# A change to a kernel

A Trainium2 kernel in Tile. Each change is traced through the code before it is run; then its result is given, and at the end why.

## The inputs

From the reference program:

~~~python
D_MODEL = 1024
BATCH = 1
SEQ = 256
DEPTH = 2
DIFF_QK_DIM = 64
DIFF_V_DIM = 2 * DIFF_QK_DIM
N_DIFF_HEADS = (D_MODEL // 2) // DIFF_V_DIM
DIFF_WIDTH = N_DIFF_HEADS * DIFF_V_DIM
SG_GROUP_DIM = 128
N_SG_GROUPS = (D_MODEL // 2) // SG_GROUP_DIM
SG_WIDTH = N_SG_GROUPS * SG_GROUP_DIM
MIX_WIDTH = DIFF_WIDTH + SG_WIDTH
CHUNK = 128
QK_COLS = N_DIFF_HEADS * 2 * DIFF_QK_DIM
IN_COLS = 2 * QK_COLS + DIFF_WIDTH + 2 * SG_WIDTH
ROPE_THETA = 10000.0
Q_BLOCK = 128
N_EXPERT_GROUPS = 4
EXPERTS_PER_GROUP = 8
N_EXPERTS = N_EXPERT_GROUPS * EXPERTS_PER_GROUP
TOP_K_IN_GROUP = 2
D_EXPERT = 512
DEEPNORM_ALPHA = (2.0 * DEPTH) ** 0.25
DEEPNORM_BETA = (8.0 * DEPTH) ** -0.25
LN_EPS = 1e-5
ADA_SCALE = 0.1
kernel_name = "hymba_diffattn_sgmlp_hmoe_deepnorm"
~~~

The reference program's inputs, by name, type and shape:

~~~text
x: float32 [1, 256, 1024]
c: float32 [1, 1024]
w_ada: float32 [2, 1024, 6144]
b_ada: float32 [2, 6144]
w_in: float32 [2, 1024, 2560]
lambda_q1: float32 [2, 64]
lambda_k1: float32 [2, 64]
lambda_q2: float32 [2, 64]
lambda_k2: float32 [2, 64]
subln_g: float32 [2, 128]
sg_ln_g: float32 [2, 4, 128]
sg_ln_b: float32 [2, 4, 128]
w_spatial: float32 [2, 4, 128, 128]
b_spatial: float32 [2, 4, 128]
w_out: float32 [2, 1024, 1024]
ln1_g: float32 [2, 1024]
ln1_b: float32 [2, 1024]
w_group: float32 [2, 1024, 4]
b_group: float32 [2, 4]
w_router: float32 [2, 4, 1024, 8]
b_router: float32 [2, 4, 8]
w_gate: float32 [2, 32, 1024, 512]
w_up: float32 [2, 32, 1024, 512]
w_down: float32 [2, 32, 512, 1024]
ln2_g: float32 [2, 1024]
ln2_b: float32 [2, 1024]
~~~

## The kernel

This version passes the check below. Parts that the changes do not touch are left out, as marked.

~~~python
import math
from contextlib import ExitStack
import concourse.bass as bass
import concourse.tile as tile
from concourse import mybir
from concourse._compat import with_exitstack
F32 = mybir.dt.float32
BF16 = mybir.dt.bfloat16
I32 = mybir.dt.int32
AF = mybir.ActivationFunctionType
ALU = mybir.AluOpType
AX = mybir.AxisListType
PSUM = bass.MemoryType.PSUM
P = 128
SLOTS = 64
RING = 16
UNCOND = 4
EPS = 1e-5
LNEXP = "natural_log_exp_and_others"
OFF = 1024.0
@with_exitstack
def kernel_body(
# ... lines 23 to 28 left out
):
    nc = tc.nc
    V, S, G, T = nc.vector, nc.scalar, nc.gpsimd, nc.tensor
    L = w_in.shape[0]
    D = x.shape[2]
    NT = x.shape[1]
    NTC = NT // P
    KD = D // P
    DE = w_gate.shape[3]
    KF = DE // P
    NE = w_gate.shape[1]
    NG = w_group.shape[2]
    EG = NE // NG
    NQ = NE // 4
    H = 4
    ALPHA = (2.0 * L) ** 0.25
    HALF = D // 2
    ctx.enter_context(tc.manual_schedule())
    ring = ctx.enter_context(tc.tile_pool(name="ring", bufs=1))
    const = ctx.enter_context(tc.tile_pool(name="const", bufs=1))
    small = ctx.enter_context(tc.tile_pool(name="small", bufs=2))
    rows = ctx.enter_context(tc.tile_pool(name="rows", bufs=2))
    pa = ctx.enter_context(tc.tile_pool(name="pa", bufs=2, space=PSUM))
    py = ctx.enter_context(tc.tile_pool(name="py", bufs=4, space=PSUM))
    pm = ctx.enter_context(tc.tile_pool(name="pm", bufs=2, space=PSUM))
    stream = []
    def add(key, src):
        stream.append((key, src))
    def add_k(keys_srcs):
        for hf in range(2):
            for key, w in keys_srcs:
                add(key + (hf,), w.rearrange("(p k) f -> p k f", k=KD)[:, 4 * hf:4 * hf + 4, :])
    def add_ada(l, qs):
        add_k([(("ada", l, q), w_ada[l][:, q * 512:(q + 1) * 512]) for q in qs])
    def add_in(l, secs):
        for s in secs:
            add_k([(("in", l, s), w_in[l][:, s * 512:(s + 1) * 512])])
    def add_out(l):
        for hf in (1, 0):
            for h in range(2):
                add(("out", l, h, hf), w_out[l][hf * 512:(hf + 1) * 512, h * 512:(h + 1) * 512]
                    .rearrange("(k p) f -> p k f", p=P))
    def add_experts(l):
        for e in range(0, NE, 2):
            for nm, w in (("gate", w_gate), ("up", w_up)):
                add_k([((nm, l, e + j), w[l, e + j]) for j in (0, 1)])
            for h in range(2):
                for j in (0, 1):
                    add(("down", l, e + j, h), w_down[l, e + j][:, h * 512:(h + 1) * 512]
                        .rearrange("(k p) f -> p k f", p=P))
    Q_, K_, V_, U_, VS_ = 0, 1, 2, 3, 4
# ... lines 80 to 95 left out
    slots = [ring.tile([P, 4 * 512], F32, tag=f"w{i}", name=f"w{i}") for i in range(RING)]
# ... lines 97 to 113 left out
    def done(*keys):
        done_keys.update(keys)
        while pos["done"] < len(stream) and stream[pos["done"]][0] in done_keys:
            held.pop(stream[pos["done"]][0])
            pos["done"] += 1
        pump()
    cT = const.tile([P, KD], F32, name="cT")
    nc.sync.dma_start(cT, c.rearrange("o (p k) -> (o p) k", k=KD))
    X = const.tile([P, NTC, KD, P], F32, name="X")
    hT = const.tile([P, KD, NT], F32, name="hT")
    def Xn(tci, half=None):
        v = X[:, tci] if half is None else X[:, tci, :, half * 64:(half + 1) * 64]
        return v.rearrange("t k p -> t p k")
    badac = const.tile([P, L, 6, KD], F32, name="badac")
    nc.sync.dma_start(badac, b_ada.rearrange("l (s p k) -> p l s k", s=6, k=KD))
    cos = const.tile([P, NTC, 32], F32, name="cos")
    nc.sync.dma_start(cos, rope_cos.rearrange("(c p) f -> p c f", p=P))
    sin = const.tile([P, NTC, 32], F32, name="sin")
    nc.sync.dma_start(sin, rope_sin.rearrange("(c p) f -> p c f", p=P))
    pump(6)
    for tci in range(NTC):
        nc.sync.dma_start(hT.rearrange("p k t -> p (k t)")[:, tci * D:(tci + 1) * D], x[0, tci * P:(tci + 1) * P, :])
    pump()
    ident = const.tile([P, P], F32, name="ident")
    G.memset(ident, 0.0)
    G.affine_select(ident, ident, pattern=[[-1, P]], base=0, channel_multiplier=1,
                    compare_op=ALU.not_equal, fill=1.0)
    identb = const.tile([P, P], BF16, name="identb")
    V.tensor_copy(identb, ident)
    maskb = const.tile([P, P], BF16, name="maskb")
    G.memset(maskb, 0.0)
    G.affine_select(maskb, maskb, pattern=[[-1, P]], base=0, channel_multiplier=1,
                    compare_op=ALU.is_ge, fill=-3.0e37)
    onesb = const.tile([P, P], BF16, name="onesb")
    G.memset(onesb, 1.0)
    upper = const.tile([P, P], BF16, name="upper")
    G.memset(upper, 1.0)
    G.affine_select(upper, upper, pattern=[[1, P]], base=0, channel_multiplier=-1,
                    compare_op=ALU.is_gt, fill=0.0)
    ones = const.tile([1, P], F32, name="ones")
    G.memset(ones, 1.0)
    iota = const.tile([P, SLOTS], F32, name="iota")
    G.iota(iota, pattern=[[1, SLOTS]], base=-int(OFF), channel_multiplier=0,
           allow_small_or_imprecise_dtypes=True)
    desc = const.tile([P, 8], F32, name="desc")
    G.iota(desc, pattern=[[-1, 8]], base=8, channel_multiplier=0, allow_small_or_imprecise_dtypes=True)
    onec = const.tile([P, 1], F32, name="onec")
    G.memset(onec, 1.0)
    dma = G.dma_start
    lncol = const.tile([P, 4, L, KD], F32, name="lncol")
    assert L == 2
    R_LN1G, R_LN1B, R_LN2G, R_LN2B, R_ADA, R_SG, R_BS, R_RT, NROW = 0, 2, 4, 6, 8, 12, 14, 15, 16
    rw3 = const.tile([P, D], BF16, name="rw3")
    pick3 = const.tile([P, 32], BF16, name="pick3")
    pick = const.tile([P, 32], F32, name="pick")
    V.tensor_tensor(pick, ident[:, 0:32], ident[:, 64:96], op=ALU.add)
    V.tensor_tensor(pick3, pick, ident[:, 96:128], op=ALU.add)
    four = const.tile([NROW, 4, 32], F32, name="four")
    V.tensor_copy(four, ident[0:NROW, 0:32].unsqueeze(1).to_broadcast([NROW, 4, 32]))
    rws = const.tile([NROW, 1], F32, name="rws")
    G.memset(rws, ALPHA)
    for r in (R_LN2G + L - 1, R_LN2B + L - 1):
        G.affine_select(rws, rws, pattern=[[0, 1]], base=-r, channel_multiplier=1,
                        compare_op=ALU.not_equal, fill=1.0)
    G.affine_select(rws, rws, pattern=[[0, 1]], base=R_ADA - 1, channel_multiplier=-1,
                    compare_op=ALU.is_ge, fill=1.0)
    sublnc = const.tile([P, L], F32, name="sublnc")
    selg = const.tile([P, 2], F32, name="selg")
    for i in range(2):
        V.tensor_tensor(selg[:, i:i + 1], ident[:, 64 * i:64 * i + 1], ident[:, 64 * i + 32:64 * i + 33], op=ALU.add)
    wrs = [const.tile([P, KD, NG + NE], F32, name=f"wr{l}") for l in range(L)]
    wTs = [const.tile([P, 4, P], F32, name=f"wT{l}") for l in range(L)]
    lam = const.tile([P, L], F32, name="lam")
    stage = {}
    def lam_init(l):
        return 0.8 - 0.6 * math.exp(-0.3 * l)
    def setup_loads(fp):
        rw = fp.tile([NROW, D], F32, tag="zu", name="rw")
# ... lines 192 to 205 left out
        lst = fp.tile([1, 4, L * 64], F32, tag="aT", name="lamst")
# ... lines 207 to 209 left out
        for l in range(L):
            wsp = fp.tile([P, 4, P], F32, tag="e", name=f"wsp{l}")
# ... lines 212 to 217 left out
        for l in range(L):
            st = fp.tile([P, 3 * P], F32, tag="aT", name=f"rst{l}")
# ... lines 220 to 225 left out
    def setup_compute():
        for l in range(L):
            wsp = stage.pop(("w", l))
            ps = pm.tile([P, 4, P], F32, tag="m", name=f"wTps{l}")
# ... lines 230 to 234 left out
        sm = const.tile([1, 2, L], F32, name="lamsm")
        V.tensor_reduce(sm, lst[:, 0::2, :].rearrange("o v (l f) -> o v l f", l=L), axis=AX.X, op=ALU.add)
        ex = const.tile([1, 2, L], F32, name="lamex")
        S.activation(ex, sm, AF.Exp)
        lr = const.tile([1, L], F32, name="lamrow")
# ... lines 240 to 242 left out
        ps = pm.tile([P, 512], F32, tag="m", name="lamps")
        T.matmul(ps[:, 0:L], ones, lr, start=True, stop=True)
        V.tensor_copy(lam, ps[:, 0:L])
    def split_rows(fp):
        rw = stage.pop("rw")
        V.tensor_scalar_mul(rw, rw, rws)
        for c0 in (0, 512):
            cs = slice(c0, c0 + 512)
            ps = pm.tile([P, 512], F32, tag="m", name="rwps")
# ... lines 252 to 254 left out
            r1 = fp.tile([P, 512], F32, tag="t2", name="rwr")
# ... lines 256 to 258 left out
            V.tensor_copy(rw3[96:P, cs], r1[96:P])
    def spread(ps, r, c0, n, start, stop):
        T.matmul(ps, pick3[:, r:r + 1].to_broadcast([P, ps.shape[0]]), rw3[:, c0:c0 + n], start=start, stop=stop)
    csl = const.tile([P, KD], F32, name="csl")
    S.activation(csl, cT, AF.Silu)
    csw = const.tile([P, KD, 32], F32, name="csw")
    V.tensor_copy(csw, csl.unsqueeze(2).to_broadcast([P, KD, 32]))
    S.preload_act_table_set(LNEXP)
    modc = const.tile([P, L, 4, KD], F32, name="modc")
    def ada_add(l, first, raw):
        src = 0 if first == 0 else 3
        V.tensor_tensor(modc[:, l, first:first + 2, :], raw, badac[:, l, src:src + 2, :], op=ALU.add)
    def ada_cols(l, first, base, pool):
        ps = pa.tile([P, 512], F32, tag="a", name=f"ada{l}_{base}")
# ... lines 273 to 278 left out
        r = pool.tile([P, 512], F32, tag="t2", name=f"adar{l}_{first}")
        S.copy(r, ps)
        raw = small.tile([P, 2, KD], F32, tag="adaraw", name=f"adaraw{l}_{first}")
        for k0 in (0, 4):
            tp = pm.tile([64, 4, 2, 2, 32], F32, tag="m", name="adaT")
# ... lines 284 to 289 left out
    def ada_cols_first(l, first, base, pool, x_in):
        raw = small.tile([P, 2, KD], F32, tag="adaraw", name=f"adaraw{l}_{first}")
        for q in range(4):
            ps = pa.tile([P, 512], F32, tag="a", name=f"ada{l}_{base}_{q}")
            for hf in range(2):
                w = held["ada", l, base + q, hf]
                for j in range(4):
                    T.matmul(ps[32 * j:32 * j + 32], csw[:, 4 * hf + j, :], w[:, j, :],
                             start=(hf == 0), stop=(hf == 1))
                done(("ada", l, base + q, hf))
            r = pool.tile([P, 512], F32, tag="t2", name=f"adar{l}_{first}_{q}")
            S.copy(r, ps)
            h = q % 2
            if q == 2:
                x_in()
            for k0 in (0, 4):
                tp = pm.tile([64, 4, 4, 32], F32, tag="m", name="adaT")
                for k in range(4):
                    T.transpose(tp[:, k].rearrange("p j c -> p (j c)"), r[:, k0 + k::KD], ident)
                V.tensor_reduce(raw[64 * h:64 * h + 64, q // 2, k0:k0 + 4], tp[:, :, :, 0], axis=AX.X, op=ALU.add)
        ada_add(l, first, raw)
    def gate_sum(l, base, which):
        ps = pa.tile([P, 512], F32, tag="a", name=f"gate{l}_{base}")
        for i in range(2):
            spread(ps[64 * i:64 * i + 32], R_ADA + 2 * l + which // 3, i * 512, 512, True, False)
        for k in range(0, KD, 2):
            for i in range(2):
                w = held["ada", l, base + i, k // 4]
                for j in range(2):
                    p0 = 64 * i + 32 * j
                    T.matmul(ps[p0:p0 + 32], csw[:, k + j, :], w[:, (k + j) % 4, :],
                             start=(k == 0 and j == 1), stop=(k == KD - 2))
            if k % 4 == 2:
                done(*[("ada", l, base + i, k // 4) for i in range(2)])
        return ps
    def gate_copy(l, which, ps, pool):
        r = pool.tile([P, 512], F32, tag="t2", name=f"gr{l}_{which}")
        S.copy(r, ps)
        return r
    def gate_finish(l, which, ps, pool, r=None):
        if r is None:
            r = gate_copy(l, which, ps, pool)
        full = rows.tile([P, D], F32, tag="row", name=f"gt{l}_{which}")
        for h in range(2):
            ps2 = pm.tile([P, 512], F32, tag="m", name="gtps")
            T.matmul(ps2, selg[:, h:h + 1].to_broadcast([P, P]), r, start=True, stop=True)
            S.activation(full[:, h * 512:(h + 1) * 512], ps2, AF.Identity, bias=onec)
        return full
    def rescale_step(h, r, op):
        ps = pm.tile([P, 512], F32, tag="m", name="rsps")
        spread(ps, r, h * 512, 512, True, True)
        for tci in range(NTC):
            V.tensor_tensor(Xn(tci, h), Xn(tci, h), ps.rearrange("t (p k) -> t p k", k=KD), op=op)
    def rescale(rg, rb):
        for h in range(2):
            rescale_step(h, rg, ALU.mult)
            rescale_step(h, rb, ALU.add)
    def affine_cols(l, sub):
        gc = small.tile([P, KD], F32, tag=f"gc{sub}", name=f"gc{l}_{sub}")
        bc = small.tile([P, KD], F32, tag=f"bc{sub}", name=f"bc{l}_{sub}")
        sh, sc = modc[:, l, 2 * sub, :], modc[:, l, 2 * sub + 1, :]
        V.tensor_scalar_add(gc, sc, 1.0)
        if sub == 0 and l == 0:
            V.tensor_copy(bc, sh)
            return gc, bc
        g, b = (lncol[:, 0, l], lncol[:, 1, l]) if sub else (lncol[:, 2, l - 1], lncol[:, 3, l - 1])
        V.tensor_tensor(bc, b, gc, op=ALU.mult)
        V.tensor_tensor(bc, bc, sh, op=ALU.add)
        V.tensor_tensor(gc, gc, g, op=ALU.mult)
        return gc, bc
    def rstd_of(dst, v, scale, shape, nm):
        ve = small.tile(shape, F32, tag="rs_v" + nm, name="rsv")
        V.tensor_scalar(ve, v, scale, EPS, op0=ALU.mult, op1=ALU.add)
        y = small.tile(shape, F32, tag="rs_y" + nm, name="rsy")
        S.activation(y, ve, AF.Ln)
        S.activation(y, y, AF.Exp, scale=-0.5)
        t = small.tile(shape, F32, tag="rs_t" + nm, name="rst")
        if shape[1] == 1:
            V.scalar_tensor_tensor(t, y, ve, y, op0=ALU.mult, op1=ALU.mult)
        else:
            V.tensor_tensor(t, y, y, op=ALU.mult)
            V.tensor_tensor(t, t, ve, op=ALU.mult)
        V.tensor_scalar(t, t, -0.5, 1.5, op0=ALU.mult, op1=ALU.add)
        V.tensor_tensor(dst, y, t, op=ALU.mult)
    def mean_rstd(st):
        mv = small.tile([P, 2], F32, tag="mv", name="mv")
        V.bn_aggr(mv, st)
        rs = small.tile([P, 1], F32, tag="rs", name="rs")
        rstd_of(rs, mv[:, 1:2], 1.0, [P, 1], "ln")
        return mv[:, 0:1], rs
    def normalise(tci):
        st = small.tile([P, 2, 6], F32, tag="bnst", name="bnst")
        flat = X[:, tci].rearrange("t k p -> t (k p)")
        for h in range(2):
            V.bn_stats(st[:, h, :], flat[:, h * 512:(h + 1) * 512])
        mu, rs = mean_rstd(st)
        V.tensor_scalar(flat, flat, mu, rs, op0=ALU.subtract, op1=ALU.mult)
    def normalise_psum(tci, ps):
        st = small.tile([P, 2, 6], F32, tag="bnst", name="bnst")
        for h in range(2):
            V.bn_stats(st[:, h, :], ps[h])
        mu, rs = mean_rstd(st)
        nm = small.tile([P, 1], F32, tag="nm", name="nm")
        V.scalar_tensor_tensor(nm, mu, -1.0, rs, op0=ALU.mult, op1=ALU.mult)
        S.activation(Xn(tci, 1), ps[1].rearrange("t (p k) -> t p k", k=KD), AF.Identity, scale=rs, bias=nm)
        V.tensor_scalar(Xn(tci, 0), ps[0].rearrange("t (p k) -> t p k", k=KD), mu, rs,
                        op0=ALU.subtract, op1=ALU.mult)
    def make_hT(gc, bc, tci):
        for kk in range(0, KD, 4):
            ps = pm.tile([P, 4, P], F32, tag="m", name="hTps")
            for k in range(4):
                T.transpose(ps[:, k, :], X[:, tci, kk + k, :], ident)
            for i in range(4):
                k = kk + i
                dst = hT[:, k, tci * P:(tci + 1) * P]
                if kk == 0:
                    V.tensor_scalar(dst, ps[:, i, :], gc[:, k:k + 1], bc[:, k:k + 1], op0=ALU.mult, op1=ALU.add)
                else:
                    S.activation(dst, ps[:, i, :], AF.Identity, scale=gc[:, k:k + 1], bias=bc[:, k:k + 1])
    def section(l, s, tci):
        ps = pa.tile([P, 512], F32, tag="a", name=f"sec{l}_{s}_{tci}")
        for k in range(KD):
            T.matmul(ps, hT[:, k, tci * P:(tci + 1) * P], held["in", l, s, k // 4][:, k % 4, :],
                     start=(k == 0), stop=(k == KD - 1))
            if tci == NTC - 1 and k % 4 == 3:
                done(("in", l, s, k // 4))
        return ps
    def mixing(l, fp, y_prev):
        gc, bc = affine_cols(l, 0)
        if l > 0:
            gsum1 = gate_sum(l, 4, 2)
            normalise_psum(0, y_prev[0])
        for tci in range(NTC):
            make_hT(gc, bc, tci)
            if tci == 0:
                if l > 0:
                    normalise_psum(1, y_prev[1])
# ... lines 427 to 432 left out
        qk = fp.tile([P, 2, H, NT], F32, tag="qk", name="qk")
        wT = wTs[l]
        rq = {}
        def rope(ps, which, tci):
            pv = ps.rearrange("t (m h f) -> t m h f", h=2, f=32)
            a = fp.tile([P, 8, 2, 32], F32, tag="t2", name="ropea")
            b = fp.tile([P, 8, 2, 32], F32, tag="t2", name="ropeb")
# ... lines 440 to 448 left out
        def qk_T(which, tci):
            a = rq.pop((which, tci))
            ps = pm.tile([P, H, P], F32, tag="m", name="qkTps")
            for h in range(H):
                T.transpose(ps[:, h, :], a[:, h * P:(h + 1) * P], ident)
            S.copy(qk[:, which, :, tci * P:(tci + 1) * P], ps)
        zv = fp.tile([P, NTC, 512], F32, tag="zv", name="zv")
        def vs_part(tci):
            ps = section(l, VS_, tci)
            S.activation(zv[:, tci, :], ps, AF.Gelu)
        def vs_norm():
            mv = small.tile([P, NTC, 4, 2], F32, tag="sgmv", name="sgmv")
            for tci in range(NTC):
                for g in range(4):
                    st = small.tile([P, 6], F32, tag="sgst", name="sgst")
                    V.bn_stats(st, zv[:, tci, g * P:(g + 1) * P])
                    V.bn_aggr(mv[:, tci, g, :], st)
            rs = small.tile([P, NTC, 4], F32, tag="sgrs", name="sgrs")
            rstd_of(rs.rearrange("p c g -> p (c g)"), mv[:, :, :, 1].rearrange("p c g -> p (c g)"), 1.0,
                    [P, NTC * 4], "sg")
            for tci in range(NTC):
                for g in range(4):
                    z = zv[:, tci, g * P:(g + 1) * P]
                    V.tensor_scalar(z, z, mv[:, tci, g, 0:1], rs[:, tci, g:g + 1], op0=ALU.subtract, op1=ALU.mult)
            for c0, op in ((0, ALU.mult), (512, ALU.add)):
                ps = pm.tile([P, 512], F32, tag="m", name="sgps")
                spread(ps, R_SG + l, c0, 512, True, True)
                for tci in range(NTC):
                    V.tensor_tensor(zv[:, tci, :], zv[:, tci, :], ps, op=op)
        kcols = [(0, P), (P, 3 * P)]
        es = {}
        def scores(h):
            s_ps = [py.tile([P, 512], F32, tag="s", name=f"s{h}_{m}") for m in range(2)]
# ... lines 482 to 489 left out
            mx = small.tile([P, 2, 2], F32, tag="mx", name="mx")
            e = fp.tile([P, 2, 3 * P], F32, tag="e", name=f"e{h}")
            sm = small.tile([P, 2, 2], F32, tag="smx", name="smx")
# ... lines 493 to 511 left out
        def a_T(h):
            e = es.pop(h)
            ps = pm.tile([P, 3, P], F32, tag="m", name="aTps")
            for i in range(3):
                T.transpose(ps[:, i, :], e[:, 0, i * P:(i + 1) * P], ident)
            t = fp.tile([P, 3, P], F32, tag="aT", name=f"aT{h}")
            V.tensor_copy(t, ps)
            aTs[h] = t
        def att(qc, vv):
            o_ps = pa.tile([P, 512], F32, tag="a", name=f"att{qc}")
            ov = o_ps.rearrange("t (h d) -> t h d", h=H)
            for h in range(H):
                vh = slice(h * P, (h + 1) * P)
                if qc == 0:
                    T.matmul(ov[:, h, :], aTs[h][:, 0, :], vv[:, 0, vh], start=True, stop=True)
                else:
                    T.matmul(ov[:, h, :], aTs[h][:, 1, :], vv[:, 0, vh], start=True, stop=False)
                    T.matmul(ov[:, h, :], aTs[h][:, 2, :], vv[:, 1, vh], start=False, stop=True)
            return ov
        def att_norm(ov, qc):
            ss = small.tile([P, H], F32, tag="attss", name="attss")
            at = fp.tile([P, H, P], F32, tag="t2", name=f"at{qc}")
            for h in range(H):
                S.activation(at[:, h, :], ov[:, h, :], AF.Square, accum_out=ss[:, h:h + 1])
            rs = small.tile([P, H], F32, tag="attrs", name="attrs")
            rstd_of(rs, ss, 1.0 / P, [P, H], "at")
            V.tensor_tensor(at, ov, rs.unsqueeze(2).to_broadcast([P, H, P]), op=ALU.mult)
            return at
        def att_T(qc, at):
            ps = pm.tile([P, H, P], F32, tag="m", name="attT")
            for h in range(H):
                T.transpose(ps[:, h, :], at[:, h, :], ident)
            V.tensor_scalar(cat[:, :, qc * P:(qc + 1) * P], ps, sublnc[:, l:l + 1], 1.0 - lam_init(l),
                            op0=ALU.mult, op1=ALU.mult)
        def spatial():
            for n in range(NTC):
                ps = py.tile([P, 512], F32, tag="s", name="mix")
                spread(ps, R_BS, l * 512, 512, True, True)
                for g in range(4):
                    T.matmul(ps[:, g * P:(g + 1) * P], zv[:, n, g * P:(g + 1) * P], wT[:, g, :],
                             start=False, stop=True, skip_group_check=True)
                zn = zu[:, :, n * P:(n + 1) * P]
                V.tensor_tensor(zn, zn, ps.rearrange("c (g t) -> c g t", g=4), op=ALU.mult)
        def u_part(g):
            ps = pa.tile([P, 512], F32, tag="a", name=f"u{g}")
            for k in range(KD):
                T.matmul(ps[:, 0:NT], held["in", l, U_, k // 4][:, k % 4, g * P:(g + 1) * P], hT[:, k, :],
                         start=(k == 0), stop=(k == KD - 1))
                if g == 3 and k % 4 == 3:
                    done(("in", l, U_, k // 4))
            S.activation(zu[:, g, :], ps[:, 0:NT], AF.Gelu)
# ... lines 563 to 568 left out
        zu = fp.tile([P, 4, NT], F32, tag="zu", name="zu")
# ... lines 570 to 579 left out
        u_part(0)
        if l > 0:
            for h in range(2):
                for r, op in ((R_LN2G, ALU.mult), (R_LN2B, ALU.add)):
                    ps = pm.tile([P, 512], F32, tag="m", name="rsps")
                    spread(ps, r + l - 1, h * 512, 512, True, True)
                    row = fp.tile([P, 512], F32, tag="t2", name="rsrow")
                    S.copy(row, ps)
                    for tci in range(NTC):
                        G.tensor_tensor(Xn(tci, h), Xn(tci, h), row.rearrange("t (p k) -> t p k", k=KD), op=op)
        vs_norm()
        u_part(1)
        u_part(2)
# ... lines 593 to 599 left out
        vv = fp.tile([P, NTC, 512], F32, tag="zv", name="vv")
# ... lines 601 to 611 left out
        cat = fp.tile([P, H, NT], F32, tag="qk", name="cat")
        ovs = [att(qc, vv) for qc in range(2)]
        o_ps = [[py.tile([P, 512], F32, tag="s", name=f"wo{tci}{h}") for h in range(2)] for tci in range(NTC)]
        def wo(tci, h, hf):
            w = held["out", l, h, hf]
            for kk in range(4):
                T.matmul(o_ps[tci][h], (cat, zu)[hf][:, kk, tci * P:(tci + 1) * P], w[:, kk, :],
                         start=(hf == 1 and kk == 0), stop=(hf == 0 and kk == 3))
            if tci == NTC - 1:
                done(("out", l, h, hf))
        for tci in range(NTC):
# ... lines 623 to 626 left out
        for tci in range(NTC):
# ... lines 628 to 631 left out
    def residual(tci, h, ps, gt, pool):
        t = pool.tile([P, 512], F32, tag="t2", name="res")
        V.tensor_tensor(t, ps, gt[:, h * 512:(h + 1) * 512], op=ALU.mult)
        xv = Xn(tci, h)
        V.tensor_tensor(xv, xv, t.rearrange("t (p k) -> t p k", k=KD), op=ALU.add)
    def one_hot_max(lg, n, nm):
        shape = [P, NTC, n]
        m = small.tile([P, NTC, 1], F32, tag="ohm" + nm, name="ohm" + nm)
        V.tensor_reduce(m, lg, axis=AX.X, op=ALU.max)
        oh = small.tile(shape, F32, tag="oh" + nm, name="oh" + nm)
        V.tensor_tensor(oh, lg, m.to_broadcast(shape), op=ALU.is_equal)
        V.tensor_tensor(oh, oh, desc[:, 0:n].unsqueeze(1).to_broadcast(shape), op=ALU.mult)
        f = small.tile([P, NTC, 1], F32, tag="ohf" + nm, name="ohf" + nm)
        V.tensor_reduce(f, oh, axis=AX.X, op=ALU.max)
        V.tensor_tensor(oh, oh, f.to_broadcast(shape), op=ALU.is_equal)
        return m, oh
    def routing(l, wr, fp):
        ada_cols(l, 2, 6, fp)
        gc, bc = affine_cols(l, 1)
        for tci in range(NTC):
            make_hT(gc, bc, tci)
        NL = NG + NE
        ps = pa.tile([P, 512], F32, tag="a", name="rt")
        lgp = ps[:, 0:NTC * NL].rearrange("p (c n) -> p c n", c=NTC)
        for tci in range(NTC):
            spread(lgp[:, tci], R_RT, l * NL, NL, True, False)
            for k in range(KD):
                T.matmul(lgp[:, tci], hT[:, k, tci * P:(tci + 1) * P], wr[:, k, :],
                         start=False, stop=(k == KD - 1))
        lg = small.tile([P, NTC, NL], F32, tag="lg", name="lg", bufs=1)
        V.tensor_copy(lg, lgp)
        gsum = gate_sum(l, 10, 5)
        gl = lg[:, :, 0:NG]
        gm, goh = one_hot_max(gl, NG, "g")
        gbs = [goh[:, tci, :].unsqueeze(2).to_broadcast([P, NG, EG]) for tci in range(NTC)]
        sh4 = [P, NTC, NG, EG]
        big = small.tile(sh4, F32, tag="big", name="big", bufs=1)
        for tci in range(NTC):
            V.tensor_tensor(big[:, tci], lg[:, tci, NG:].rearrange("p (g e) -> p g e", g=NG), gbs[tci], op=ALU.mult)
        sel = small.tile([P, NTC, EG], F32, tag="sel", name="sel")
# ... lines 672 to 675 left out
        both = small.tile([P, NTC, EG], F32, tag="both", name="both")
        V.tensor_tensor(both, o1, o2, op=ALU.add)
        mk = small.tile(sh4, BF16, tag="mk", name="mk")
        for tci in range(NTC):
            V.tensor_tensor(mk[:, tci], gbs[tci], both[:, tci, :].unsqueeze(1).to_broadcast([P, NG, EG]), op=ALU.mult)
        mkf = mk.rearrange("p c g e -> p c (g e)")
        ps3 = pa.tile([P, 512], F32, tag="a", name="rt3")
# ... lines 683 to 689 left out
        ge = small.tile([P, NTC, NG], F32, tag="ge", name="ge")
        V.tensor_tensor(ge, gl, gm.to_broadcast([P, NTC, NG]), op=ALU.subtract)
        S.activation(ge, ge, AF.Exp)
        d = small.tile([P, NTC, 1], F32, tag="dd", name="dd")
        V.tensor_tensor(d, m2, m1, op=ALU.subtract)
        S.activation(d, d, AF.Exp)
        posm = small.tile([P, NTC, NE], F32, tag="posm", name="posm")
        V.scalar_tensor_tensor(posm, mkf, -OFF, pos_ps, op0=ALU.mult, op1=ALU.add)
        def rest(pool):
            gp = small.tile([P, NTC, 1], F32, tag="gp", name="gp")
            V.tensor_reduce(gp, ge, axis=AX.X, op=ALU.add)
            V.reciprocal(gp, gp)
            w1 = small.tile([P, NTC, 1], F32, tag="w1", name="w1")
# ... lines 703 to 705 left out
            w2 = small.tile([P, NTC, 1], F32, tag="w2", name="w2")
# ... lines 707 to 710 left out
            comb = small.tile(sh4, F32, tag="comb", name="comb")
# ... lines 712 to 714 left out
            counts[l] = small.tile([1, NE], I32, tag="cn", name="cn")
            V.tensor_copy(counts[l], cnt_ps[0:1, :])
            ovc = small.tile([P, NTC, NE], F32, tag="ovc", name="ovc")
            V.tensor_scalar(ovc, pos_ps, float(SLOTS), None, op0=ALU.is_ge)
            V.tensor_tensor(ovc, ovc, combf, op=ALU.mult)
            cm = small.tile([P, 1], F32, tag="cm", name="cm")
            V.tensor_reduce(cm, cnt_ps, axis=AX.X, op=ALU.max)
            ci = small.tile([P, 1], I32, tag="ci", name="ci")
# ... lines 723 to 725 left out
    def experts(l, gc, bc, posm, rest, gsum, mp):
        Gs, Ws, XTs = {}, {}, {}
        def selection(q):
            g = mp.tile([P, NTC, 4 * SLOTS], F32, tag="G", name=f"G{q}")
            for tci in range(NTC):
                sh = [P, 4, SLOTS]
                V.tensor_tensor(g[:, tci, :].rearrange("p (e s) -> p e s", s=SLOTS), iota.unsqueeze(1).to_broadcast(sh),
                                posm[:, tci, 4 * q:4 * q + 4].unsqueeze(2).to_broadcast(sh), op=ALU.is_equal)
            Gs[q] = g
        def weights(q):
            w = mp.tile([P, NTC, 4 * SLOTS], F32, tag="W", name=f"W{q}")
            for tci in range(NTC):
                sh = [P, 4, SLOTS]
                V.tensor_tensor(w[:, tci, :].rearrange("p (e s) -> p e s", s=SLOTS),
                                Gs[q][:, tci, :].rearrange("p (e s) -> p e s", s=SLOTS),
                                comb[:, tci, 4 * q:4 * q + 4].unsqueeze(2).to_broadcast(sh), op=ALU.mult)
            Ws[q] = w
        def gather(q):
            g = Gs[q]
            for j in range(2):
                XTs[2 * q + j] = mp.tile([P, KD, P], F32, tag="XT", name=f"XT{2 * q + j}", bufs=3)
            for kk in range(0, KD, 2):
                ps = pm.tile([P, 2, 2, P], F32, tag="m", name="gps")
# ... lines 749 to 761 left out
        y = [[py.tile([P, 512], F32, tag="s", name=f"y{tci}{h}") for h in range(2)] for tci in range(NTC)]
        wts, eos = {}, {}
        def proj(i, nm):
            xt = XTs[i]
            ps = pa.tile([P, 512], F32, tag="a", name=f"{nm}{i}")
            for k in range(KD):
                for j in range(2):
                    T.matmul(ps[64 * j:64 * j + 64], xt[:, k, 64 * j:64 * j + 64],
                             held[nm, l, 2 * i + j, k // 4][:, k % 4, :], start=(k == 0), stop=(k == KD - 1))
                if k % 4 == 3:
                    done(*[(nm, l, 2 * i + j, k // 4) for j in range(2)])
            return ps
        def scatter(i, tci):
            wt, eo = (wts.pop(i), eos.pop(i)) if tci == NTC - 1 else (wts[i], eos[i])
            for h in range(2):
                T.matmul(y[tci][h], wt[:, tci, :], eo[:, h, :],
                         start=(i == 0), stop=(i == NE // 2 - 1))
        def add_x():
            for tci in range(NTC):
                for h in range(2):
                    T.matmul(y[tci][h], ident, Xn(tci, h), start=False, stop=False)
        def w_T(i):
            w = Ws[i // 2]
            ps = pm.tile([P, NTC, P], F32, tag="m", name="wtps")
            for tci in range(NTC):
                T.transpose(ps[:, tci, :], w[:, tci, (i % 2) * P:(i % 2 + 1) * P], ident)
            t = mp.tile([P, NTC, P], F32, tag="wt", name=f"wt{i}", bufs=1)
            S.copy(t, ps)
            wts[i] = t
# ... lines 791 to 793 left out
        comb, ovc, ci = rest(mp)
        gt2 = None
        weights(0)
        for i in range(NE // 2):
            gps = proj(i, "gate")
            sg = mp.tile([P, 512], F32, tag="sg", name=f"sg{i}", bufs=1)
# ... lines 800 to 806 left out
            a = mp.tile([P, 512], F32, tag="a", name=f"act{i}", bufs=1)
# ... lines 808 to 812 left out
            ps = pm.tile([P, KF, P], F32, tag="m", name="atps")
            for kk in range(KF):
                T.transpose(ps[:, kk, :], a[:, kk * P:(kk + 1) * P], ident)
            aT = mp.tile([P, KF, P], F32, tag="aT", name=f"eaT{i}", bufs=1)
            V.tensor_copy(aT, ps)
            if i > 0:
                scatter(i - 1, 1)
            w_T(i)
            if i % 2 == 1 and i // 2 + 1 < NQ:
                weights(i // 2 + 1)
            eo = mp.tile([P, 2, 512], F32, tag="eo", name=f"eo{i}", bufs=1)
            for h in range(2):
                ps = pm.tile([P, 512], F32, tag="m", name="dps")
                for kk in range(KF):
                    for j in range(2):
                        T.matmul(ps[64 * j:64 * j + 64], aT[:, kk, 64 * j:64 * j + 64],
                                 held["down", l, 2 * i + j, h][:, kk, :],
                                 start=(kk == 0), stop=(kk == KF - 1))
                V.tensor_tensor(eo[:, h, :], ps, gt2[:, h * 512:(h + 1) * 512], op=ALU.mult)
                done(*[("down", l, 2 * i + j, h) for j in range(2)])
            eos[i] = eo
            if i == NE // 2 - 3:
                rescale(R_LN1G + l, R_LN1B + l)
                if l + 1 == L:
                    for nm, r in (("g", R_LN2G), ("b", R_LN2B)):
                        if nm == "g":
                            fin[nm] = rows.tile([P, D], F32, tag="row", name="fing")
                        else:
                            fin[nm] = mp.tile([P, D], F32, tag="fin", name="finb", bufs=1)
                        for h in range(2):
                            ps = pm.tile([P, 512], F32, tag="m", name="finps")
                            spread(ps, r + l, h * 512, 512, True, True)
                            S.copy(fin[nm][:, h * 512:(h + 1) * 512], ps)
            if i == NE // 2 - 2:
                add_x()
        S.preload_act_table_set(LNEXP)
        for tci in range(NTC):
            scatter(NE // 2 - 1, tci)
        return y, ovc, ci, gt2
    def spill(l, ovc, ci, gt, y, mp):
        n = nc.values_load(ci[0:1, 0:1], min_val=0, max_val=NT)
        with tc.If(n > SLOTS):
            for tci in range(NTC):
                for h in range(2):
                    V.tensor_copy(Xn(tci, h), y[tci][h].rearrange("t (p k) -> t p k", k=KD))
            with tc.For_i(0, NE, 1) as e:
                for kk in range(KF):
                    f0 = kk * P
                    wg = mp.tile([P, KD, P], F32, tag="XT", name="ovg", bufs=3)
                    G.dma_start(wg, w_gate[l][bass.ds(e, 1), :, f0:f0 + P].rearrange(
                        "o (p k) f -> p (o k) f", k=KD))
                    wu = mp.tile([P, KD, P], F32, tag="XT", name="ovu", bufs=3)
                    G.dma_start(wu, w_up[l][bass.ds(e, 1), :, f0:f0 + P].rearrange(
                        "o (p k) f -> p (o k) f", k=KD))
                    wd = mp.tile([P, D], F32, tag="eo", name="ovd", bufs=1)
                    G.dma_start(wd, w_down[l][bass.ds(e, 1), f0:f0 + P, :].rearrange("o p f -> p (o f)"))
                    gps = pa.tile([P, 512], F32, tag="a", name="ovgp")
                    ups = pa.tile([P, 512], F32, tag="a", name="ovup")
                    for ps, w in ((gps, wg), (ups, wu)):
                        for k in range(KD):
                            T.matmul(ps[:, 0:NT], w[:, k, :], hT[:, k, :], start=(k == 0), stop=(k == KD - 1))
                    aT = mp.tile([P, NT], F32, tag="sg", name="ova", bufs=1)
                    S.activation(aT, gps[:, 0:NT], AF.Silu)
                    V.tensor_tensor(aT, aT, ups[:, 0:NT], op=ALU.mult)
                    for tci in range(NTC):
                        for h in range(2):
                            T.matmul(y[tci][h], aT[:, tci * P:(tci + 1) * P], wd[:, h * 512:(h + 1) * 512],
                                     start=(kk == 0), stop=(kk == KF - 1))
                for tci in range(NTC):
                    for h in range(2):
                        t = mp.tile([P, 512], F32, tag="t2", name="ovt")
                        V.tensor_scalar_mul(t, y[tci][h], ovc[:, tci, bass.ds(e, 1)])
                        V.tensor_tensor(t, t, gt[:, h * 512:(h + 1) * 512], op=ALU.mult)
                        xv = Xn(tci, h)
                        V.tensor_tensor(xv, xv, t.rearrange("t (p k) -> t p k", k=KD), op=ALU.add)
            for tci in range(NTC):
                for h in range(2):
                    T.matmul(y[tci][h], ident, Xn(tci, h), start=True, stop=True)
    y = None
    fin = {}
    for l in range(L):
        with tc.tile_pool(name=f"front{l}", bufs=2) as fp0:
            class FP:
                bufs = {"t2": 3, "qk": 1, "zv": 1, "e": 2, "aT": 4, "zu": 1}
                def tile(self, shape, dt, tag, name, bufs=None):
                    return fp0.tile(shape, dt, tag=tag, name=name + f"_{l}", bufs=bufs or self.bufs[tag])
            fp = FP()
            if l == 0:
                setup_loads(fp)
                def x_in():
                  for tci in range(NTC):
                    xn = hT.rearrange("p k t -> p (k t)")[:, tci * D:(tci + 1) * D]
                    (V.tensor_copy if tci else S.copy)(X[:, tci], xn.rearrange("t (p k) -> t k p", k=KD))
                ada_cols_first(0, 0, 0, fp, x_in)
            mixing(l, fp, y)
            gc, bc, posm, rest, gsum = routing(l, wrs[l], fp)
        with tc.tile_pool(name=f"moe{l}", bufs=2) as mp0:
            class MP:
                bufs = {"t2": 1, "G": 1, "W": 1}
                def tile(self, shape, dt, tag, name, bufs=None):
                    return mp0.tile(shape, dt, tag=tag, name=name + f"_{l}", bufs=bufs or self.bufs[tag])
            mp = MP()
            y, ovc, ci, gt2 = experts(l, gc, bc, posm, rest, gsum, mp)
            spill(l, ovc, ci, gt2, y, mp)
            S.preload_act_table_set(LNEXP)
            if l + 1 == L:
                for tci in range(NTC):
                    st = small.tile([P, 2, 6], F32, tag="bnst", name="bnst")
                    for h in range(2):
                        V.bn_stats(st[:, h, :], y[tci][h])
                    mu, rs = mean_rstd(st)
                    for h in range(2):
                        o = mp.tile([P, 512], F32, tag=("sg", "a")[h], name=f"o{tci}{h}", bufs=1)
                        c0 = slice(h * 512, (h + 1) * 512)
                        V.scalar_tensor_tensor(o, y[tci][h], mu, fin["g"][:, c0], op0=ALU.subtract, op1=ALU.mult)
                        V.scalar_tensor_tensor(o, o, rs, fin["b"][:, c0], op0=ALU.mult, op1=ALU.add)
                        (nc.sync if h else S).dma_start(out[0, tci * P:(tci + 1) * P, c0], o)
_INS = ['x', 'c', 'w_ada', 'b_ada', 'w_in', 'lambda_q1', 'lambda_k1', 'lambda_q2', 'lambda_k2', 'subln_g',
        'sg_ln_g', 'sg_ln_b', 'w_spatial', 'b_spatial', 'w_out', 'ln1_g', 'ln1_b', 'w_group', 'b_group',
        'w_router', 'b_router', 'w_gate', 'w_up', 'w_down', 'ln2_g', 'ln2_b']
_OUTS = [((1, 256, 1024), 'float32')]
def _rope_tables(seq, dim):
    import numpy as _np
    inv = 1.0 / (_np.float32(10000.0) ** (_np.arange(0, dim, 2, dtype=_np.float32) / _np.float32(dim)))
    ang = _np.arange(seq, dtype=_np.float32)[:, None] * inv[None, :].astype(_np.float32)
    return _np.cos(ang).astype(_np.float32), _np.sin(ang).astype(_np.float32)
def kernel(**inputs):
# ... lines 940 to 946 left out
    def take(name, a):
        arrays[f"in_{name}_dram"] = a
        args.append(nc.dram_tensor(f"in_{name}_dram", a.shape, _mybir.dt.from_np(a.dtype),
                                   kind="ExternalInput").ap())
# ... lines 951 to 955 left out
    for i, (shape, dtype) in enumerate(_OUTS):
        args.append(nc.dram_tensor(f"out_{i}_dram", shape, _mybir.dt.from_np(_np.dtype(dtype)),
# ... lines 958 to 963 left out
~~~

## The check

Each version is built for the chip and then run in the instruction-level simulator with its race detector on. The run must end, and the outputs must be finite and agree with the reference within bounds. A version can fail by a data race, a semaphore race, a deadlock, NaN or inf, wrong values, a read of memory that it has not written, or a refusal by the build. The simulator fills memory that was never written with NaN and refuses most reads of bytes that still belong to an earlier tile. Tile gives a tile its slot at its first write; tiles of one tag take their slots in the order in which the code first writes them, while other ready work may be reordered; a deadlock over slots is found when the kernel is built. The race detector takes semaphore waits and drains, with what follows from them, as order. Queue order serves between TensorE's matmuls and transposes, except in the row-tile case below; on another engine it does not order a compute instruction's write after an earlier compute instruction's read, whatever the distance. It also counts as data races, when nothing orders them, two engines on one PSUM bank and 32-partition quadrant, reads included; two matmuls from different row tiles of one tiling mode into one bank and quadrant; and two Pool instructions in which different Q7 cores both read or both write the same 16 partitions, the cores being counted from each operand's start partition. A wait on an engine's compute instruction covers its earlier compute instructions. Most reads of SBUF or PSUM bytes last written under another tensor's name are refused, padding included.

## Change 1, to the kernel above

~~~diff
--- before.py
+++ after.py
@@ -384,10 +384,8 @@
             V.bn_stats(st[:, h, :], flat[:, h * 512:(h + 1) * 512])
         mu, rs = mean_rstd(st)
         V.tensor_scalar(flat, flat, mu, rs, op0=ALU.subtract, op1=ALU.mult)
-    def normalise_psum(tci, ps):
-        st = small.tile([P, 2, 6], F32, tag="bnst", name="bnst")
-        for h in range(2):
-            V.bn_stats(st[:, h, :], ps[h])
+    def normalise_psum(tci, ps, st):
+        V.bn_stats(st[:, 1, :], ps[1])
         mu, rs = mean_rstd(st)
         nm = small.tile([P, 1], F32, tag="nm", name="nm")
         V.scalar_tensor_tensor(nm, mu, -1.0, rs, op0=ALU.mult, op1=ALU.mult)
@@ -414,16 +412,16 @@
             if tci == NTC - 1 and k % 4 == 3:
                 done(("in", l, s, k // 4))
         return ps
-    def mixing(l, fp, y_prev):
+    def mixing(l, fp, y_prev, sts):
         gc, bc = affine_cols(l, 0)
         if l > 0:
             gsum1 = gate_sum(l, 4, 2)
-            normalise_psum(0, y_prev[0])
+            normalise_psum(0, y_prev[0], sts[0])
         for tci in range(NTC):
             make_hT(gc, bc, tci)
             if tci == 0:
                 if l > 0:
-                    normalise_psum(1, y_prev[1])
+                    normalise_psum(1, y_prev[1], sts[1])
                 q0 = section(l, Q_, 0)
                 if l > 0:
                     gt1 = gate_finish(l, 2, gsum1, fp)
@@ -456,7 +454,7 @@
         def vs_part(tci):
             ps = section(l, VS_, tci)
             S.activation(zv[:, tci, :], ps, AF.Gelu)
-        def vs_norm():
+        def vs_stats():
             mv = small.tile([P, NTC, 4, 2], F32, tag="sgmv", name="sgmv")
             for tci in range(NTC):
                 for g in range(4):
@@ -466,6 +464,8 @@
             rs = small.tile([P, NTC, 4], F32, tag="sgrs", name="sgrs")
             rstd_of(rs.rearrange("p c g -> p (c g)"), mv[:, :, :, 1].rearrange("p c g -> p (c g)"), 1.0,
                     [P, NTC * 4], "sg")
+            return mv, rs
+        def vs_norm(mv, rs):
             for tci in range(NTC):
                 for g in range(4):
                     z = zv[:, tci, g * P:(g + 1) * P]
@@ -577,6 +577,7 @@
         qk_T(1, 1)
         vs_part(1)
         S.preload_act_table_set(LNEXP)
+        mv, rs = vs_stats()
         u_part(0)
         if l > 0:
             for h in range(2):
@@ -587,8 +588,8 @@
                     S.copy(row, ps)
                     for tci in range(NTC):
                         G.tensor_tensor(Xn(tci, h), Xn(tci, h), row.rearrange("t (p k) -> t p k", k=KD), op=op)
-        vs_norm()
         u_part(1)
+        vs_norm(mv, rs)
         u_part(2)
         u_part(3)
         S.preload_act_table_set(LNEXP)
@@ -652,12 +653,20 @@
             make_hT(gc, bc, tci)
         NL = NG + NE
         ps = pa.tile([P, 512], F32, tag="a", name="rt")
-        lgp = ps[:, 0:NTC * NL].rearrange("p (c n) -> p c n", c=NTC)
+        for k in range(0, KD, 2):
+            for j in range(2):
+                T.matmul(ps[64 * j:64 * j + NL, 0:NT], wr[:, k + j, :], hT[:, k + j, :],
+                         start=(k == 0), stop=(k == KD - 2))
+        lgT = fp.tile([P, NT], F32, tag="zu", name="lgT")
+        V.tensor_copy(lgT[0:NL], ps[0:NL, 0:NT])
+        S.copy(lgT[64:64 + NL], ps[64:64 + NL, 0:NT])
+        ps2 = pa.tile([P, 512], F32, tag="a", name="rt2")
+        lgp = ps2[:, 0:NTC * NL].rearrange("p (c n) -> p c n", c=NTC)
         for tci in range(NTC):
             spread(lgp[:, tci], R_RT, l * NL, NL, True, False)
-            for k in range(KD):
-                T.matmul(lgp[:, tci], hT[:, k, tci * P:(tci + 1) * P], wr[:, k, :],
-                         start=False, stop=(k == KD - 1))
+            for j in range(2):
+                T.matmul(lgp[:, tci], lgT[64 * j:64 * j + NL, tci * P:(tci + 1) * P],
+                         ident[64 * j:64 * j + NL, 64 * j:64 * j + NL], start=False, stop=(j == 1))
         lg = small.tile([P, NTC, NL], F32, tag="lg", name="lg", bufs=1)
         V.tensor_copy(lg, lgp)
         gsum = gate_sum(l, 10, 5)
@@ -771,9 +780,9 @@
                 if k % 4 == 3:
                     done(*[(nm, l, 2 * i + j, k // 4) for j in range(2)])
             return ps
-        def scatter(i, tci):
-            wt, eo = (wts.pop(i), eos.pop(i)) if tci == NTC - 1 else (wts[i], eos[i])
-            for h in range(2):
+        def scatter(i, tci, hs=(0, 1)):
+            wt, eo = wts[i], eos[i]
+            for h in hs:
                 T.matmul(y[tci][h], wt[:, tci, :], eo[:, h, :],
                          start=(i == 0), stop=(i == NE // 2 - 1))
         def add_x():
@@ -817,10 +826,13 @@
             V.tensor_copy(aT, ps)
             if i > 0:
                 scatter(i - 1, 1)
+                wts.pop(i - 1)
+                eos.pop(i - 1)
             w_T(i)
             if i % 2 == 1 and i // 2 + 1 < NQ:
                 weights(i // 2 + 1)
             eo = mp.tile([P, 2, 512], F32, tag="eo", name=f"eo{i}", bufs=1)
+            eos[i] = eo
             for h in range(2):
                 ps = pm.tile([P, 512], F32, tag="m", name="dps")
                 for kk in range(KF):
@@ -830,26 +842,20 @@
                                  start=(kk == 0), stop=(kk == KF - 1))
                 V.tensor_tensor(eo[:, h, :], ps, gt2[:, h * 512:(h + 1) * 512], op=ALU.mult)
                 done(*[("down", l, 2 * i + j, h) for j in range(2)])
-            eos[i] = eo
+                if i == NE // 2 - 1:
+                    for tci in range(NTC):
+                        scatter(i, tci, (h,))
+                    if h == 0:
+                        sts = [small.tile([P, 2, 6], F32, tag="bnst", name=f"bnst{tci}") for tci in range(NTC)]
+                        for tci in range(NTC):
+                            V.bn_stats(sts[tci][:, 0, :], y[tci][0])
             if i == NE // 2 - 3:
                 rescale(R_LN1G + l, R_LN1B + l)
-                if l + 1 == L:
-                    for nm, r in (("g", R_LN2G), ("b", R_LN2B)):
-                        if nm == "g":
-                            fin[nm] = rows.tile([P, D], F32, tag="row", name="fing")
-                        else:
-                            fin[nm] = mp.tile([P, D], F32, tag="fin", name="finb", bufs=1)
-                        for h in range(2):
-                            ps = pm.tile([P, 512], F32, tag="m", name="finps")
-                            spread(ps, r + l, h * 512, 512, True, True)
-                            S.copy(fin[nm][:, h * 512:(h + 1) * 512], ps)
             if i == NE // 2 - 2:
                 add_x()
         S.preload_act_table_set(LNEXP)
-        for tci in range(NTC):
-            scatter(NE // 2 - 1, tci)
-        return y, ovc, ci, gt2
-    def spill(l, ovc, ci, gt, y, mp):
+        return y, sts, ovc, ci, gt2
+    def spill(l, ovc, ci, gt, y, sts, mp):
         n = nc.values_load(ci[0:1, 0:1], min_val=0, max_val=NT)
         with tc.If(n > SLOTS):
             for tci in range(NTC):
@@ -888,8 +894,8 @@
             for tci in range(NTC):
                 for h in range(2):
                     T.matmul(y[tci][h], ident, Xn(tci, h), start=True, stop=True)
-    y = None
-    fin = {}
+                V.bn_stats(sts[tci][:, 0, :], y[tci][0])
+    y, sts = None, None
     for l in range(L):
         with tc.tile_pool(name=f"front{l}", bufs=2) as fp0:
             class FP:
@@ -904,7 +910,7 @@
                     xn = hT.rearrange("p k t -> p (k t)")[:, tci * D:(tci + 1) * D]
                     (V.tensor_copy if tci else S.copy)(X[:, tci], xn.rearrange("t (p k) -> t k p", k=KD))
                 ada_cols_first(0, 0, 0, fp, x_in)
-            mixing(l, fp, y)
+            mixing(l, fp, y, sts)
             gc, bc, posm, rest, gsum = routing(l, wrs[l], fp)
         with tc.tile_pool(name=f"moe{l}", bufs=2) as mp0:
             class MP:
@@ -912,21 +918,30 @@
                 def tile(self, shape, dt, tag, name, bufs=None):
                     return mp0.tile(shape, dt, tag=tag, name=name + f"_{l}", bufs=bufs or self.bufs[tag])
             mp = MP()
-            y, ovc, ci, gt2 = experts(l, gc, bc, posm, rest, gsum, mp)
-            spill(l, ovc, ci, gt2, y, mp)
+            y, sts, ovc, ci, gt2 = experts(l, gc, bc, posm, rest, gsum, mp)
+            spill(l, ovc, ci, gt2, y, sts, mp)
             S.preload_act_table_set(LNEXP)
             if l + 1 == L:
+                fg = mp.tile([P, D], F32, tag="XT", name="fing", bufs=3)
+                fb = []
+                for h in range(2):
+                    ps = pa.tile([P, 512], F32, tag="a", name="fingps")
+                    spread(ps, R_LN2G + l, h * 512, 512, True, True)
+                    S.copy(fg[:, h * 512:(h + 1) * 512], ps)
+                for h in range(2):
+                    fb.append(pm.tile([P, 512], F32, tag="m", name="finbps"))
+                    spread(fb[h], R_LN2B + l, h * 512, 512, True, True)
+                mr = []
                 for tci in range(NTC):
-                    st = small.tile([P, 2, 6], F32, tag="bnst", name="bnst")
-                    for h in range(2):
-                        V.bn_stats(st[:, h, :], y[tci][h])
-                    mu, rs = mean_rstd(st)
+                    V.bn_stats(sts[tci][:, 1, :], y[tci][1])
+                    mr.append(mean_rstd(sts[tci]))
+                for tci in range(NTC):
+                    mu, rs = mr[tci]
                     for h in range(2):
                         o = mp.tile([P, 512], F32, tag=("sg", "a")[h], name=f"o{tci}{h}", bufs=1)
-                        c0 = slice(h * 512, (h + 1) * 512)
-                        V.scalar_tensor_tensor(o, y[tci][h], mu, fin["g"][:, c0], op0=ALU.subtract, op1=ALU.mult)
-                        V.scalar_tensor_tensor(o, o, rs, fin["b"][:, c0], op0=ALU.mult, op1=ALU.add)
-                        (nc.sync if h else S).dma_start(out[0, tci * P:(tci + 1) * P, c0], o)
+                        V.scalar_tensor_tensor(o, y[tci][h], mu, fg[:, h * 512:(h + 1) * 512], op0=ALU.subtract, op1=ALU.mult)
+                        V.scalar_tensor_tensor(o, o, rs, fb[h], op0=ALU.mult, op1=ALU.add)
+                        (nc.sync if h else S).dma_start(out[0, tci * P:(tci + 1) * P, h * 512:(h + 1) * 512], o)
 _INS = ['x', 'c', 'w_ada', 'b_ada', 'w_in', 'lambda_q1', 'lambda_k1', 'lambda_q2', 'lambda_k2', 'subln_g',
         'sg_ln_g', 'sg_ln_b', 'w_spatial', 'b_spatial', 'w_out', 'ln1_g', 'ln1_b', 'w_group', 'b_group',
         'w_router', 'b_router', 'w_gate', 'w_up', 'w_down', 'ln2_g', 'ln2_b']
~~~

### Trace

**1. The hunks, in order.**
- a. `normalise_psum` receives `st` (tag `bnst`, `small`, 2 bufs) and fills only half 1.
- b. `mixing` passes `sts[0]` and `sts[1]`.
- c. `vs_norm` is split; `vs_stats` returns `mv` (`sgmv`) and `rs` (`sgrs`).
- d. `vs_stats` moves before `u_part(0)`, `vs_norm` after `u_part(1)`.
- e. `routing`: logits are formed transposed in `ps` (tag `a`, partitions 0:36 and 64:100), copied to `lgT` (tag `zu`, 1 buf), then multiplied back by blocks of `ident` into a new `ps2` (tag `a`).
- f. `scatter` takes `hs`; the pops move into the loop and `eos[i]` is set earlier.
- g. The last scatter runs per `h`; `sts` are allocated and half 0 is filled; the `fin` block is removed.
- h. `spill` rewrites `sts[tci][:, 0, :]` inside the `If`.
- i. The tail builds `fg` (tag `XT`), `fb` (tag `m`, PSUM) and `mr`.

**2. Hunk e, first matmuls.** NL = 4 + 32 = 36, NT = 256. `wr[:, k + j, :]` is [128, 36] stationary and `hT[:, k + j, :]` is [128, 256] moving.
- k=0: j=0 writes `ps[0:36, 0:256]` with start; j=1 writes `ps[64:100, 0:256]` with start.
- k=2 and k=4 add; k=6 = KD − 2 stops.

Does the second start wipe the first group's bits? The j=0 group covers quadrants 0 and 1, the j=1 group quadrants 2 and 3. The Trainium skill, PSUM — Partial Sum Buffer, says a first matmul clears bits only in the quadrants it writes. The groups are independent, holding the even-k and odd-k sums. Both contract over all 128 rows, so they differ by column tile only.

**3. The two copies out of `ps`.** `V.tensor_copy(lgT[0:NL], ps[0:NL, 0:NT])` reads quadrants 0 and 1; `S.copy(lgT[64:64 + NL], ps[64:64 + NL, 0:NT])` reads quadrants 2 and 3. Two engines share the bank but no quadrant. Each reads only partitions written in step 2. Starts 0 and 64 are quadrant starts. Partitions 36:64 and 100:128 of `lgT` stay unwritten, and the later reads `lgT[64 * j:64 * j + NL, ...]` avoid them.

**4. The slot of `lgT`.** Tag `zu` has one slot. The printed readers of `zu` are `spatial` and `wo`, all in `mixing`, before `routing`, and none depends on `lgT`. The size, 256 × 4 = 1 KiB, is below the 4 KiB of `zu`. The next layer opens a new `front` pool. No cycle arises here.

**5. Slots of tag `a` (2 bufs).** The first-write order becomes `rt`, `rt2`, `gsum`, `rt3`.
- `rt` is freed by the two copies, and `gsum` takes its slot.
- `rt2` is freed by `V.tensor_copy(lg, lgp)`, and `rt3` takes its slot.
- `gsum` and `rt3` are then live together, with two slots available.

The release of `gsum` in `experts` is in lines left out.

**6. Values in `ps2`.** `lgp[:, 0]` is columns 0:36 and `lgp[:, 1]` is columns 36:72 of one bank, on all 128 partitions.
- tci=0: `spread` starts, j=0 adds `lgT[0:36, 0:128].T @ ident[0:36, 0:36]`, j=1 adds `lgT[64:100, 0:128].T @ ident[64:100, 64:100]` and stops.
- tci=1: `spread` starts again and clears the bank's bits after the first group has issued its last matmul; columns 0:36 keep their data.

Both `ident` blocks are 36×36 identities. The sum is bias plus even-k plus odd-k logits, the old quantity.

**7. Row tiles of those matmuls.** The changed line is
`T.matmul(lgp[:, tci], lgT[64 * j:64 * j + NL, tci * P:(tci + 1) * P], ident[64 * j:64 * j + NL, 64 * j:64 * j + NL], start=False, stop=(j == 1))`.

Both operands have 36 partitions, starting at 0 for j=0 and at 64 for j=1. The Trainium skill, TensorE: Matmul & The Clock Gate, says the row position of a tile follows the operands' start partition in SBUF. So j=0 sits in array rows 0 to 35 and j=1 in rows 64 to 99, with the same K=36, M=128 shape: two row tiles of one tiling mode. Both write the same columns of the same bank in all four quadrants, back to back on the TensorE queue.

Is anything beyond queue order placed between them? j=0 waits for the VectorE copy and j=1 for the ScalarE copy. The ScalarE copy depends on the step 2 matmuls, not on j=0, so that wait does not follow from j=0's completion. Tile gives two TensorE instructions on one bank queue order only, and the printed lines add no drain or wait. The PSUM page of the Trainium skill says different row tiles cannot write one bank at the same time and that software must synchronise them. The check counts this pair as a data race and excludes queue order across row tiles. It occurs at layer 0, tci=0, on every schedule.

**8. Hunks c and d.** `vs_stats` reads `zv` after `vs_part(1)` has written chunk 1. `mv` and `rs` each have their own tag with 2 bufs and one tile per layer. `vs_norm` takes its `m` tiles after the `rsps` tiles, which `S.copy` frees. The first reader of the normalised `zv` is `spatial`, whose call is left out; `u_part(1)` does not touch `zv`.

**9. Hunks f and g.** At i=1, `scatter(0, 1)` runs with start, then the pops remove key 0. The call for tci=0 is in lines left out; under the old code it had to precede the tci=1 call that popped, so the keys still exist for it. At i=15, h=0, `scatter(15, tci, (0,))` reads `wts[15]` from `w_T(15)` and `eo[:, 0, :]`, just written, and stops `y[tci][0]`. `add_x` at i=14 came earlier. `bn_stats` then reads finished sums, while the h=1 matmuls go to the other banks `y[tci][1]`.

**10. Tag `bnst`.** The two `sts` fill both slots until `bn_aggr` runs in the next `mixing` or in the tail. `normalise_psum` completes half 1 before `mean_rstd`, and both calls come early in `mixing`. The calls to `normalise`, which allocates the same tag, are left out. In `spill`, half 0 is rewritten after the restart matmuls of that `tci`, so it matches the new `y`.

**11. Hunk i.** The first `scalar_tensor_tensor` reads `y` from PSUM and `fg` from SBUF; the second reads `o` from SBUF and `fb[h]` from PSUM. Each has one PSUM tensor input. `fb` holds both `m` slots and nothing later asks for `m`. `mr` keeps two `mv` and two `rs` tiles, equal to the 2 bufs. `fg` is 4 KiB, the size of an `XT` tile, and is fully written by two copies. The 4 KiB `fin` tag disappears, so space shrinks.

**12. Weighing.** Steps 2 to 6 and 8 to 11 close on the printed lines, apart from the left-out calls noted. Step 7 does not close: two matmuls from row tiles 0 and 64 accumulate into one bank of `ps2` with only queue order between them. It is met in `routing` of layer 0, ahead of all the expert and tail changes. A build refusal or slot deadlock in unseen lines would come earlier, but no printed line points to one. The forecast is a data race in PSUM.

Verdict before the run: it fails with a data race (chance of passing: 8 in 100).

### Result

The version failed with a data race.

~~~text
PsumBankConflict: PSUM bank conflict (core 0): PE WRITE(rt2_1146) and the earlier PE WRITE(rt2_1146) both use PSUM bank 0, partitions 0-31, and nothing orders them: the earlier instruction is PE instruction #460 and engine PE is only synchronized with PE instructions through #457. PSUM collision: two Tensor Engine matmuls from different row tiles (stationary operands at SBUF partitions 0 and 64, tiling mode 64x128) write the same PSUM bank quadrant (partitions 0-127 and 0-127) without ordering. The PE array runs different row tiles of one tiling mode concurrently; on trn2 this is NRT error 1004 (PSUM_COLLISION) at 4 or more fp32 columns per matmul and silently wrong sums at 1-2 columns.
Prior Instruction I-1148 :  PE Matmult wait:S[DVE_49]>=211 out=[dt.float32@rt2_1146_set:[[512, 128], [1, 36]]] in=[dt.float32@ident_122_set:[[128, 36], [1, 36]], dt.float32@lgT_0_1143_set:[[256, 36], [1, 128]]] start_tensor_calc=False stop_tensor_calc=False tile_size=(64, 128) tile_position=(0, 0) 
Current Instruction I-1149 :  PE Matmult wait:S[Activation_49]>=75 out=[dt.float32@rt2_1146_set:[[512, 128], [1, 36]]] in=[dt.float32@ident_122_set+8256:[[128, 36], [1, 36]], dt.float32@lgT_0_1143_set+16384:[[256, 36], [1, 128]]] start_tensor_calc=False stop_tensor_calc=True tile_size=(64, 128) tile_position=(64, 0) 
~~~

## Trying a fix

Step 7 already found this fault: I-1148 is its j=0 matmul at tile_position (0, 0), I-1149 its j=1 matmul at (64, 0). Both write rt2_1146 in mode 64x128, and their waits, DVE_49>=211 and Activation_49>=75, are for the two copies into lgT and do not cover I-1148. Both logit halves need one row position.

~~~diff
--- before.py
+++ after.py
@@ -658,7 +658,7 @@
                 T.matmul(ps[64 * j:64 * j + NL, 0:NT], wr[:, k + j, :], hT[:, k + j, :],
                          start=(k == 0), stop=(k == KD - 2))
-        lgT = fp.tile([P, NT], F32, tag="zu", name="lgT")
-        V.tensor_copy(lgT[0:NL], ps[0:NL, 0:NT])
-        S.copy(lgT[64:64 + NL], ps[64:64 + NL, 0:NT])
+        lgT = fp.tile([P, 2, NT], F32, tag="zu", name="lgT")
+        S.copy(lgT[0:NL, 0, :], ps[0:NL, 0:NT])
+        V.tensor_copy(lgT[0:NL, 1, :], ps[64:64 + NL, 0:NT])
         ps2 = pa.tile([P, 512], F32, tag="a", name="rt2")
         lgp = ps2[:, 0:NTC * NL].rearrange("p (c n) -> p c n", c=NTC)
@@ -666,6 +666,6 @@
             spread(lgp[:, tci], R_RT, l * NL, NL, True, False)
             for j in range(2):
-                T.matmul(lgp[:, tci], lgT[64 * j:64 * j + NL, tci * P:(tci + 1) * P],
-                         ident[64 * j:64 * j + NL, 64 * j:64 * j + NL], start=False, stop=(j == 1))
+                T.matmul(lgp[:, tci], lgT[0:NL, j, tci * P:(tci + 1) * P],
+                         ident[0:NL, 0:NL], start=False, stop=(j == 1))
         lg = small.tile([P, NTC, NL], F32, tag="lg", name="lg", bufs=1)
         V.tensor_copy(lg, lgp)
~~~

Both matmuls now start at SBUF partition 0, in one row tile, so queue order serves between them. The column-tiled sums stay. lgT grows to 2 KiB, still below the 4 KiB of zu. The new risk is the VectorE copy from partitions 64:100 to 0:36; the tensor_reduce in ada_cols_first already moves partitions the other way. ScalarE and VectorE still read different quadrants. A fault in the unrun expert or tail changes may remain hidden, though the trace found none there. Chance of passing: 83 in 100.

The patched version passed the check.

The run confirms that both short matmuls at row position (0, 0) pass; the patched version was not run on a chip. This cures the fault, since the two writes no longer sit in different row tiles and queue order serves between them. It gives up the second row tile, while the split by column tile stays. The exchange of engines for the two copies was not tested alone, so no run shows that it was needed.

## Why change 1 failed

The rule that decides the case stands in the message and in step 7: matmuls from different row tiles of one tiling mode may not write one PSUM bank and quadrant unsynchronised, and queue order does not separate them. The message adds that a chip raises error 1004 from 4 fp32 columns upward, so the 36 columns here would harm a chip run (not run). Before the change, the logit matmuls contracted over all 128 rows of `hT`, so there was no second row tile.

The trace in hindsight. Step 7 decided it, and its account of the pair holds.

The message settles that the build neither refused the kernel nor found a slot deadlock. Steps 5, 8, 9 and 10 rested partly on left-out lines; the patched version leaves that code unchanged and passes, so those doubts close for the simulator only. No second fault showed.

To carry over. When a change leaves matmuls of one tiling mode in different row tiles, with operands that start at SBUF partitions such as 0 and 64, check whether they write the same PSUM bank and quadrant. Queue order does not separate such row tiles, and a wait on another engine orders the later one only if what it waits for itself follows the completion of the earlier one.
